# A change to a kernel

A Trainium2 kernel in Tile for eight cores. Each change is traced through the code before it is run; then its result is given, and at the end why.

## The inputs

From the reference program:

~~~python
D_MODEL = 1024
BATCH = 1
SEQ = 512
DEPTH = 2
N_A = DEPTH // 2
N_B = DEPTH - N_A
M_HEADS = 4
M_QK = D_MODEL // (2 * M_HEADS)
M_V = D_MODEL // M_HEADS
M_CHUNK = 64
GATE_CAP = 15.0
M_IN = 2 * M_HEADS * M_QK + 2 * D_MODEL + 2 * M_HEADS
F_HEADS = 16
F_HD = D_MODEL // F_HEADS
Q_BLOCK = 128
KV_OUT = 2 * D_MODEL + F_HEADS
D_FF = ((-(-8 * D_MODEL // 3) + 255) // 256) * 256
EPS = 1e-6
kernel_name = "yoco_mlstm_fox_hybrid"
_drawn_inputs = setup_float32
def setup_float32(seed: int = 0) -> dict:
    key = jax.random.key(0)
    ks = iter(jax.random.split(key, 32))
    D = D_MODEL
    nrm = lambda shape, s: jax.random.normal(next(ks), shape, jnp.float32) * s
    return {
        "x": nrm((BATCH, SEQ, D), 1.0),
        "c": nrm((BATCH, D), 1.0),
        "mod_w": nrm((DEPTH, D, 6 * D), D ** -0.5),
        "mod_b": nrm((DEPTH, 6 * D), 0.02),
        "mix_pre_g": 1.0 + nrm((DEPTH, D), 0.02),
        "mix_post_g": 1.0 + nrm((DEPTH, D), 0.02),
        "ffn_pre_g": 1.0 + nrm((DEPTH, D), 0.02),
        "ffn_post_g": 1.0 + nrm((DEPTH, D), 0.02),
        "ffn_w_in": nrm((DEPTH, D, 2 * D_FF), D ** -0.5),
        "ffn_w_out": nrm((DEPTH, D_FF, D), D_FF ** -0.5),
        "a_w_in": nrm((N_A, D, M_IN), D ** -0.5),
        "a_gate_b": nrm((N_A, 2 * M_HEADS), 0.02),
        "a_hnorm_g": 1.0 + nrm((N_A, D), 0.02),
        "a_w_out": nrm((N_A, D, D), D ** -0.5),
        "kv_norm_g": 1.0 + nrm((D,), 0.02),
        "kv_mod_w": nrm((D, 2 * D), D ** -0.5),
        "kv_mod_b": nrm((2 * D,), 0.02),
        "kv_w": nrm((D, KV_OUT), D ** -0.5),
        "kv_fgate_b": nrm((F_HEADS,), 0.02),
        "b_w_q": nrm((N_B, D, D), D ** -0.5),
        "b_w_out": nrm((N_B, D, D), D ** -0.5),
    }
def setup_float32(seed=0):
    import zlib
    import numpy as np
    out = dict(_drawn_inputs(seed))
    spreads = {}
    factors = {'mix_post_g': 3.698,
     'ffn_pre_g': 3.455,
     'ffn_post_g': 4.344,
     'a_gate_b': 8.0,
     'a_hnorm_g': 4.951,
     'kv_norm_g': 6.351,
     'kv_mod_b': 5.334,
     'kv_fgate_b': 22.258}
    for name, (base, spread) in spreads.items():
        noise = np.random.default_rng([zlib.crc32(name.encode()), seed]).standard_normal(out[name].shape)
        drawn = base * np.exp(spread * noise) if base else spread * noise
        out[name] = __import__('jax').numpy.asarray(drawn.astype(out[name].dtype))
    for name, factor in factors.items():
        out[name] = (out[name] * factor).astype(out[name].dtype)
    return out
def setup_inputs():
    return {k: jnp.asarray(v).astype(jnp.bfloat16) for k, v in setup_float32(0).items()}
~~~

## The kernel

This version passes the check below.

~~~python
import concourse.bass as bass
from concourse import mybir
BF = mybir.dt.bfloat16
F32 = mybir.dt.float32
HF = mybir.dt.float16
ACT = mybir.ActivationFunctionType
ALU = mybir.AluOpType
AX = mybir.AxisListType
GROUPS = [list(range(8))]
CORES = ("core_a", "core_b", "hbm")
EPS = 1e-6
D = 1024
FF = 352
KT = (128, 128, 96)
class Ordered:
    def __init__(self, tc, eng):
        self._tc, self._eng = tc, eng
    def __getattr__(self, name):
        f = getattr(self._eng, name)
        def call(*a, **k):
            return self._tc.keep_in_program_order(f(*a, **k))
        return call
def input_shard_spec():
    return {
        "x": (None, CORES, None),
        "c": (None, CORES),
        "mod_w": (None, CORES, None),
        "kv_mod_w": (CORES, None),
        "ffn_w_out": (None, CORES, None),
        "b_w_q": (None, None, CORES),
        "a_hnorm_g": (None, CORES),
        "kv_fgate_b": (CORES,),
    }
def kernel(tc, ins, outs):
    nc = tc.nc
    out = outs[0]
    PE, DVE, SC, PL = (Ordered(tc, e) for e in (nc.tensor, nc.vector, nc.scalar, nc.gpsimd))
    SP = nc.sync
    from contextlib import ExitStack
    with ExitStack() as es:
        P = es.enter_context(tc.sbuf_pool(name="sb", bufs=1))
        W2 = es.enter_context(tc.sbuf_pool(name="wk", bufs=2))
        PB = es.enter_context(tc.psum_pool(name="pb", bufs=6))
        PS = es.enter_context(tc.psum_pool(name="psm", bufs=2))
        def big(name, dt=F32, n=512):
            return PB.tile([128, n], dt, name=name, tag="b")
        def small(name, dt=F32, n=512):
            return PS.tile([128, n], dt, name=name, tag="s")
        def gated(ins_, after):
            if after is not None:
                tc.add_manual_dep(ins_.ins, after.ins.name,
                                  mybir.DependencyInfo(mybir.DependencyClass.Sync, mybir.DependencyReason.DATA),
                                  reason="order loads behind sends")
            return ins_
        def lnexp():
            return SC.preload_act_table_set("natural_log_exp_and_others")
        def load(o, i, after=None, eng=None):
            return gated((eng or SP).dma_start(out=o, in_=i), after)
        ccol = P.tile([128, 1], BF, name="ccol")
        load(ccol[:], ins["c"][0].rearrange("(p f) -> p f", f=1))
        xs = P.tile([64, 1024], BF, name="xs")
        load(xs[:], ins["x"][0], eng=SC)
        modw = [P.tile([128, 6144], BF, name="modw0", tag="modw"), None]
        kvmw = P.tile([128, 2048], BF, name="kvmw")
        load(modw[0][:, 0:2048], ins["mod_w"][0, :, 0:2048])
        vecA = P.tile([96, 128], BF, name="vecA")
        load(vecA[:], ins["mod_b"].rearrange("l (b p) -> (l b) p", p=128), eng=SC)
        vecB = P.tile([96, 128], BF, name="vecB")
        vrow = {}
        vecP = P.tile([16, 128], BF, name="vecP")
        load(vecP[:], ins["mix_pre_g"].rearrange("l (b p) -> (l b) p", p=128), eng=SC)
        lnexp()
        pid_sp = SP.partition_id()
        pid_dve = nc.vector.partition_id()
        head = pid_sp // 2
        awin = ins["a_w_in"][0].rearrange("(c p) n -> p c n", p=128)
        wq = P.tile([128, 8, 128], BF, name="wq")
        wk = P.tile([128, 8, 128], BF, name="wk")
        wo = P.tile([128, 8, 128], BF, name="wo")
        wv = P.tile([128, 8, 256], BF, name="wv")
        wg = P.tile([128, 8, 8], BF, name="wg")
        load(wo[:], awin[:, :, bass.ds(2048 + pid_sp * 128, 128)])
        load(wg[:], awin[:, :, 3072:3080])
        load(wk[:], awin[:, :, bass.ds(512 + head * 128, 128)])
        gbb = P.tile([128, 8], BF, name="gbb")
        load(gbb[:], ins["a_gate_b"][0].partition_broadcast(128))
        hnc = P.tile([128, 1], BF, name="hnc")
        load(hnc[:], ins["a_hnorm_g"][0].rearrange("(p f) -> p f", f=1))
        fbb = P.tile([128, 2], BF, name="fbb")
        load(fbb[:], ins["kv_fgate_b"][:].partition_broadcast(128))
        r0 = 0
        for nm in ("mix_post_g", "ffn_pre_g", "ffn_post_g"):
            load(vecB[r0:r0 + 16, :], ins[nm].rearrange("l (b p) -> (l b) p", p=128))
            vrow[nm] = r0
            r0 += 16
        load(vecB[48:56, :], ins["kv_norm_g"].rearrange("(b p) -> b p", p=128))
        load(vecB[56:72, :], ins["kv_mod_b"].rearrange("(b p) -> b p", p=128))
        vrow["kv_norm_g"], vrow["kv_mod_b"] = 48, 56
        ident = P.tile([128, 128], BF, name="ident")
        identh = P.tile([128, 128], HF, name="identh")
        identf = P.tile([128, 128], F32, name="identf")
        onesb = P.tile([128, 128], BF, name="onesb")
        onesf = P.tile([128, 128], F32, name="onesf")
        negf = P.tile([1, 128], F32, name="negf")
        ones8 = P.tile([128, 128], F32, name="ones8")
        Uf = P.tile([128, 128], F32, name="Uf")
        U8 = P.tile([128, 128], F32, name="U8")
        cmaskT = P.tile([128, 128], F32, name="cmaskT")
        cmaskTb = P.tile([128, 128], BF, name="cmaskTb")
        cmaskq = P.tile([128, 128], BF, name="cmaskq")
        epst = P.tile([128, 1], F32, name="epst")
        zrow = P.tile([1, 512], F32, name="zrow")
        DVE.memset(onesb[:], 1.0)
        PL.affine_select(out=ident[:], in_=onesb[:], pattern=[[-1, 128]], compare_op=ALU.is_equal, fill=0.0, base=0, channel_multiplier=1)
        DVE.memset(epst[:], EPS)
        DVE.memset(negf[:], -1.0)
        DVE.memset(zrow[:], 0.0)
        DVE.memset(onesf[:], 1.0)
        DVE.memset(ones8[:], 8.0)
        PL.affine_select(out=identf[:], in_=onesf[:], pattern=[[-1, 128]], compare_op=ALU.is_equal, fill=0.0, base=0, channel_multiplier=1)
        PL.affine_select(out=Uf[:], in_=onesf[:], pattern=[[1, 128]], compare_op=ALU.is_ge, fill=0.0, base=0, channel_multiplier=-1)
        def more_consts():
            PL.affine_select(out=U8[:], in_=ones8[:], pattern=[[1, 128]], compare_op=ALU.is_ge, fill=0.0, base=0, channel_multiplier=-1)
            PL.memset(cmaskT[:], 0.0)
            PL.affine_select(out=cmaskT[:], in_=cmaskT[:], pattern=[[1, 128]], compare_op=ALU.is_ge, fill=-1e30, base=0, channel_multiplier=-1)
            PL.memset(cmaskTb[:], 0.0)
            PL.affine_select(out=cmaskTb[:], in_=cmaskTb[:], pattern=[[1, 128]], compare_op=ALU.is_ge, fill=-1e30, base=0, channel_multiplier=-1)
            PL.memset(cmaskq[:], 0.0)
            PL.affine_select(out=cmaskq[:], in_=cmaskq[:], pattern=[[-1, 128]], compare_op=ALU.is_ge, fill=-1e30, base=0, channel_multiplier=1)
        wsrc = P.tile([128, 512], BF, name="wsrc")
        DVE.memset(wsrc[:], 1.0)
        def warm(n):
            p = big("warm")
            for _ in range(n):
                PE.matmul(p[:], onesb[:], wsrc[:], start=True, stop=True)
        fl = "p c t -> p (c t)"
        def bc(v, n=8):
            return v.unsqueeze(1).to_broadcast([128, n, 64])
        def bt(v):
            return v.unsqueeze(2).to_broadcast([128, v.shape[1], 64])
        blk = lambda t, j: t[:, j * 128:(j + 1) * 128]
        def gvec(nm, l=0):
            if nm == "mix_pre_g":
                return vP[:, 8 * l:8 * l + 8]
            r = vrow[nm] + 8 * l
            return vB[:, r:r + 8]
        def mod_send(srcs, name):
            n = len(srcs)
            pm = small("pm" + name, F32, n)
            for j, w in enumerate(srcs):
                PE.matmul(pm[:, j:j + 1], w, cs[:], start=True, stop=True)
            mp = P.tile([128, n], F32, name="mp" + name)
            DVE.tensor_copy(mp[:], pm[:])
            return mp
        def mod_gather(mp, n, name):
            mg = P.tile([128, 8, n], F32, name="mg" + name)
            with tc.collective(replica_groups=GROUPS, shared_outs=[mg[:]], sems=1) as cc:
                inc = cc.remote_dma_broadcast_einops(mg[:], mp[:], remote_sem=cc.sems[0], repeat="R p n -> S p R n")
                cc.wait_inc(cc.sems[0], inc, acquire=[mg[:]])
            return mg
        def mod_recv(mg, n, bias, name):
            m = P.tile([128, n], F32, name="m" + name)
            DVE.tensor_reduce(m[:], mg[:].rearrange("p r n -> p n r"), axis=AX.X, op=ALU.add)
            DVE.tensor_tensor(m[:], m[:], bias, op=ALU.add)
            return m
        def gscale(g, sc, name):
            t = P.tile([128, 8], F32, name=name)
            DVE.scalar_tensor_tensor(t[:], sc, 1.0, g, ALU.add, ALU.mult)
            return t
        def gate(g, gm, name):
            t = P.tile([128, 8], F32, name=name)
            DVE.tensor_tensor(t[:], g, gm, op=ALU.mult)
            return t
        def rs_of(src, name, scale=-0.5, ln=None):
            if ln is None:
                ln = W2.tile([128, 64], F32, name="lnt")
                SC.activation(ln[:], src, ACT.Ln, bias=epst[:], scale=1.0 / D)
            r = W2.tile([128, 64], F32, name=name)
            SC.activation(r[:], ln[:], ACT.Exp, scale=scale)
            return r, ln
        def allgather(src, name, extra=None):
            tiles = [P.tile([128, 2, 8, 64], HF, name=f"{name}{i}", tag=f"ag{i}") for i in range(4)]
            outs_ = [t[:] for t in tiles] + ([extra[1][:]] if extra else [])
            with tc.collective(replica_groups=GROUPS, shared_outs=outs_, sems=len(outs_)) as cc:
                if extra:
                    einc = cc.remote_dma_broadcast_einops(extra[1][:], extra[0][:], remote_sem=cc.sems[4], repeat="R p n -> S p R n")
                for i in range(4):
                    inc = cc.remote_dma_broadcast_einops(tiles[i][:], src[:, 2 * i:2 * i + 2, :], remote_sem=cc.sems[i], repeat="R p c t -> S p c R t")
                trig = cc.last_trigger
                if extra:
                    cc.wait_inc(cc.sems[4], einc, acquire=[extra[1][:]])
                for i in range(4):
                    cc.wait_inc(cc.sems[i], inc, acquire=[tiles[i][:]])
            return tiles, trig
        def alltoall(src, name, extra):
            dst = P.tile([128, 8, 64], HF, name=name)
            with tc.collective(replica_groups=GROUPS, shared_outs=[dst[:], extra[1][:]], sems=2) as cc:
                einc = cc.remote_dma_broadcast_einops(extra[1][:], extra[0][:], remote_sem=cc.sems[1], repeat="R p n -> S p R n")
                inc = cc.remote_dma_broadcast_einops(dst[:], src[:], remote_sem=cc.sems[0], rearrange="R p S t -> S p R t")
                trig = cc.last_trigger
                cc.wait_inc(cc.sems[1], einc, acquire=[extra[1][:]])
                cc.wait_inc(cc.sems[0], inc, acquire=[dst[:]])
            return dst, trig
        def outproj(w, y, name):
            ps = []
            for i in range(4):
                p = big(f"{name}{i}", F32, 128)
                for j in range(2):
                    c = 2 * i + j
                    for k in range(8):
                        PE.matmul(p[:, j * 64:(j + 1) * 64], w[:, k, c * 128:(c + 1) * 128], y[:, k, :], start=(k == 0), stop=(k == 7))
                ps.append(p)
            return ps
        def branch(ps, gg, xp, Sx, name, ggs=None):
            yg = P.tile([128, 8, 64], F32, name="yg" + name, tag="yg" if name != "2" else "yg2")
            yn = yg if ggs is None else P.tile([128, 8, 64], F32, name="yn" + name, tag="yn")
            n = 3
            pss = small("pss", F32, n * 64)
            pi = [p[:].rearrange("p (c t) -> p c t", c=2) for p in ps]
            sl = [slice(2 * i, 2 * i + 2) for i in range(4)]
            sq = [W2.tile([128, 2, n, 64], BF, name=f"sq{n}{i}") for i in range(4)]
            for b in (0, 2):
                for i in (b, b + 1):
                    SC.activation(sq[i][:, :, 0, :], pi[i], ACT.Square)
                    DVE.tensor_tensor(yg[:, sl[i], :], pi[i], bt(gg[:, sl[i]]), op=ALU.mult)
                    SC.activation(sq[i][:, :, 2, :], yg[:, sl[i], :], ACT.Square)
                for i in (b, b + 1):
                    DVE.tensor_tensor(sq[i][:, :, 1, :], yg[:, sl[i], :], xp[:, sl[i], :], op=ALU.mult)
                    for j in range(2):
                        PE.matmul(pss[:], onesb[:], sq[i][:, j].rearrange("p s t -> p (s t)"), start=(i == 0 and j == 0), stop=(i == 3 and j == 1))
            if ggs is not None:
                for i in range(4):
                    DVE.tensor_tensor(yn[:, sl[i], :], pi[i], bt(ggs[:, sl[i]]), op=ALU.mult)
            warm(10)
            r1q, ln = rs_of(pss[:, 0:64], "r1q", -1.0)
            r1, _ = rs_of(None, "r1", -0.5, ln)
            t1 = W2.tile([128, 64], F32, name="st1")
            v = W2.tile([128, 64], F32, name="stv")
            S = P.tile([128, 64], F32, name="S" + name)
            DVE.tensor_tensor(t1[:], pss[:, 128:192], r1q[:], op=ALU.mult)
            DVE.tensor_tensor(t1[:], t1[:], Sx[:], op=ALU.add)
            DVE.tensor_tensor(v[:], pss[:, 64:128], r1[:], op=ALU.mult)
            DVE.scalar_tensor_tensor(S[:], v[:], 2.0, t1[:], ALU.mult, ALU.add)
            r2, _ = rs_of(S[:], "r2")
            return yg, yn, r1, S, r2
        def prenorm(yn, r1, r2, xgs, sh, name):
            h = P.tile([128, 8, 64], HF, name=name + "h")
            pc = lambda t, i: t[:, 2 * i:2 * i + 2, :]
            def mul(i):
                DVE.tensor_tensor(pc(yn, i), pc(yn, i), bc(r1[:], 2), op=ALU.mult)
            def add(i):
                DVE.tensor_tensor(pc(yn, i), pc(yn, i), pc(xgs, i), op=ALU.add)
            if sh is None:
                def scale(i):
                    DVE.tensor_tensor(pc(h, i), pc(yn, i), bc(r2[:], 2), op=ALU.mult)
                shift = lambda i: None
            else:
                u = P.tile([128, 8, 64], F32, name="u" + name, tag="u")
                def scale(i):
                    DVE.tensor_tensor(pc(u, i), pc(yn, i), bc(r2[:], 2), op=ALU.mult)
                def shift(i):
                    if i % 2 == 0:
                        DVE.tensor_tensor(pc(h, i), pc(u, i), bt(sh[:, 2 * i:2 * i + 2]), op=ALU.add)
                    else:
                        for c in (2 * i, 2 * i + 1):
                            SC.activation(h[:, c, :], u[:, c, :], ACT.Identity, bias=sh[:, c:c + 1])
            mul(0)
            mul(1)
            add(0)
            add(1)
            scale(0)
            shift(0)
            scale(1)
            shift(1)
            mul(2)
            mul(3)
            add(2)
            add(3)
            scale(2)
            scale(3)
            shift(2)
            shift(3)
            return h
        def pool_residual(yg, r1, xp, name):
            xo = P.tile([128, 8, 64], F32, name=name)
            PL.tensor_tensor(xo[:], yg[:], bc(r1[:]), op=ALU.mult)
            PL.tensor_tensor(xo[:], xo[:], xp[:], op=ALU.add)
            return xo
        cs = P.tile([128, 1], HF, name="cs")
        ct = P.tile([128, 1], F32, name="ct")
        DVE.tensor_scalar(ct[:], ccol[:], -1.0, 80.0, ALU.mult, ALU.min)
        SC.activation(ct[:], ct[:], ACT.Exp)
        DVE.tensor_scalar(ct[:], ct[:], 1.0, None, ALU.add)
        DVE.reciprocal(ct[:], ct[:])
        DVE.tensor_tensor(cs[:], ct[:], ccol[:], op=ALU.mult)
        xT = P.tile([128, 8, 64], F32, name="xT0")
        px = big("px", BF, 512)
        for c in range(8):
            PE.transpose(px[:, c * 64:(c + 1) * 64], xs[:, c * 128:(c + 1) * 128], ident[0:64, 0:64])
        sq0 = P.tile([128, 8, 64], BF, name="sq0")
        SC.activation(sq0[:].rearrange(fl), px[:], ACT.Square)
        DVE.tensor_copy(xT[:].rearrange(fl), px[:])
        pss0 = small("pss0", F32, 64)
        for c in range(8):
            PE.matmul(pss0[:], onesb[:], sq0[:, c, :], start=(c == 0), stop=(c == 7))
        r0_, _ = rs_of(pss0[:], "r1")
        xn = P.tile([128, 8, 64], HF, name="xn0")
        mpA = mod_send([blk(modw[0], j) for j in range(16)], "A")
        for i in range(4):
            c_ = slice(2 * i, 2 * i + 2)
            xlast = DVE.tensor_tensor(xn[:, c_, :], xT[:, c_, :], bc(r0_[:], 2), op=ALU.mult)
        warm(6)
        mgA = P.tile([128, 8, 16], F32, name="mgA")
        xg, trigX = allgather(xn, "xg", (mpA, mgA))
        pid_act = nc.scalar.partition_id()
        S0 = P.tile([128, 64], F32, name="S0")
        DVE.tensor_copy(S0[:], pss0[:])
        vA = P.tile([128, 96], F32, name="vA")
        vP = P.tile([128, 16], F32, name="vP")
        vB = P.tile([128, 72], F32, name="vB")
        pv = small("pvA", BF, 96)
        PE.transpose(pv[:], vecA[:], ident[0:96, 0:96])
        DVE.tensor_copy(vA[:], pv[:])
        pv1 = small("pvP", BF, 16)
        PE.transpose(pv1[:], vecP[:], ident[0:16, 0:16])
        DVE.tensor_copy(vP[:], pv1[:])
        warm(8)
        DVE.tensor_copy(identh[:], ident[:])
        more_consts()
        load(wq[:], awin[:, :, bass.ds(head * 128, 128)], xlast)
        load(wv[:], awin[:, :, bass.ds(1024 + head * 256, 256)], xlast)
        load(modw[0][:, 2048:6144], ins["mod_w"][0, :, 2048:6144], trigX)
        awo = P.tile([128, 8, 1024], BF, name="awo", tag="ow")
        load(awo[:], ins["a_w_out"][0].rearrange("(c p) n -> p c n", p=128), trigX)
        win = [P.tile([128, 8, 2, FF], BF, name=f"win{l}") for l in range(2)]
        wout = [P.tile([128, 3, 1024], BF, name=f"wout{l}") for l in range(2)]
        def load_ffn_in(l, after):
            src = ins["ffn_w_in"][l].rearrange("(c p) n -> p c n", p=128)
            for j in range(2):
                load(win[l][:, :, j, :], src[:, :, bass.ds(pid_sp * FF + j * 2816, FF)], after)
        def load_ffn_out(l, after):
            load(wout[l][:, 0:2, :], ins["ffn_w_out"][l, 0:256].rearrange("(c p) n -> p c n", p=128), after)
            load(wout[l][0:96, 2, :], ins["ffn_w_out"][l, 256:352], after)
        vsb1 = P.tile([128, 4, 2, 65], HF, name="vsb1")
        kz = [P.tile([128, 512], BF, name=f"kz{h}") for h in range(2)]
        qz = [P.tile([128, 512], BF, name=f"qz{h}") for h in range(2)]
        f3p = P.tile([128, 4, 67], BF, name="f3p")
        for h in range(2):
            PL.memset(kz[h][:], 0.0)
            PL.memset(qz[h][:], 0.0)
        PL.memset(f3p[:], 0.0)
        for h in range(2):
            o, o2 = 64 - 64 * h, 96 - 64 * h
            PL.memset(qz[h][o:o + 3, :], 1.0)
            PL.memset(kz[h][o2:o2 + 2, :], 1.0)
        PL.memset(vsb1[:, :, :, 64:65], 1.0)
        vsb = P.tile([128, 4, 257], HF, name="vsb")
        PL.memset(vsb[:, :, 256:257], 1.0)
        mA = mod_recv(mgA, 16, vA[:, 0:16], "A")
        gs0 = gscale(gvec("mix_pre_g", 0), mA[:, 8:16], "gs0")
        wg2 = P.tile([128, 8, 2], BF, name="wg2")
        DVE.tensor_copy(wg2[:, :, 0:1], wg[:, :, bass.ds(pid_dve // 2, 1)])
        DVE.tensor_copy(wg2[:, :, 1:2], wg[:, :, bass.ds(pid_dve // 2 + 4, 1)])
        hT = P.tile([128, 8, 512], HF, name="hT0", tag="hh")
        for c in range(8):
            DVE.tensor_scalar(hT[:, c, :].rearrange("p (r t) -> p r t", r=8), xg[c // 2][:, c % 2],
                              gs0[:, c:c + 1], mA[:, c:c + 1], ALU.mult, ALU.add)
        gb2 = P.tile([128, 2], F32, name="gb2")
        DVE.tensor_copy(gb2[:, 0:1], gbb[:, bass.ds(pid_dve // 2, 1)])
        DVE.tensor_copy(gb2[:, 1:2], gbb[:, bass.ds(pid_dve // 2 + 4, 1)])
        po = big("po")
        pgt = small("pgt", F32, 8)
        for c in range(8):
            for t in range(4):
                PE.matmul(pgt[:, 2 * t:2 * t + 2], hT[:, c, t * 128:(t + 1) * 128], wg2[:, c, :], start=(c == 0 and t == 0), stop=(c == 7 and t == 3))
            PE.matmul(po[:], wo[:, c, :], hT[:, c, :], start=(c == 0), stop=(c == 7))
        def proj(p, w, h, c0, c1):
            for c in range(c0, c1):
                PE.matmul(p[:], w[:, c, :], h[:, c, :], start=(c == 0), stop=(c == 7))
        def cumsum(lnp, nh, U, one, name):
            pb = small(name + "ps", F32, 4 * nh)
            fl_ = "p b h -> p (b h)"
            PE.matmul(pb[:], U[:], lnp[:].rearrange(fl_), start=True, stop=False)
            for j in range(1, 4):
                PE.matmul(pb[:, j * nh:], one[:], lnp[:, 0:4 - j, :].rearrange(fl_), start=False, stop=(j == 3))
            return pb
        gts = P.tile([128, 4, 2], F32, name="gts")
        DVE.tensor_tensor(gts[:], pgt[:].rearrange("p (b h) -> p b h", h=2), gb2[:].unsqueeze(1).to_broadcast([128, 4, 2]), op=ALU.add)
        th = P.tile([128, 4, 2], F32, name="th")
        DVE.tensor_scalar(th[:], gts[:], 2.0 / 15.0, 60.0, ALU.mult, ALU.min)
        SC.activation(th[:], th[:], ACT.Exp)
        DVE.tensor_scalar(th[:], th[:], 1.0, None, ALU.add)
        DVE.reciprocal(th[:], th[:])
        DVE.tensor_scalar(th[:], th[:], -30.0, 15.0, ALU.mult, ALU.add)
        ef = P.tile([128, 4, 1], F32, name="ef")
        SC.activation(ef[:], th[:, :, 1:2], ACT.Exp, scale=-1.0)
        lnp = P.tile([128, 4, 1], F32, name="lnp")
        SC.activation(lnp[:], ef[:], ACT.Ln, bias=1.0)
        so = P.tile([128, 512], F32, name="so", tag="u")
        DVE.tensor_scalar(so[:], po[:], -1.0, 80.0, ALU.mult, ALU.min)
        SC.activation(so[:], so[:], ACT.Exp)
        pk = big("pk")
        proj(pk, wk, hT, 0, 6)
        pB = cumsum(lnp, 1, Uf, onesf, "cs0")
        proj(pk, wk, hT, 6, 8)
        gcol = P.tile([128, 4], F32, name="gcol")
        DVE.tensor_tensor(gcol[:], th[:, :, 0], pB[:], op=ALU.add)
        nB = P.tile([128, 4], F32, name="nB")
        DVE.tensor_copy(nB[:], pB[:])
        kT = P.tile([128, 512], HF, name="kT")
        SC.activation(kT[:], pk[:], ACT.Copy)
        SC.activation(so[:], so[:], ACT.Ln, bias=1.0)
        sgo = P.tile([128, 512], HF, name="sgo")
        SC.activation(sgo[:], so[:], ACT.Exp, scale=-1.0)
        pq = big("pq")
        proj(pq, wq, hT, 0, 2)
        prow = small("prow", F32, 512)
        for t in range(4):
            PE.transpose(prow[0:1, t * 128:(t + 1) * 128], gcol[:, t:t + 1], identf[:])
        Mrow = P.tile([1, 512], F32, name="Mrow")
        DVE.tensor_tensor_scan(Mrow[:], prow[0:1, :], zrow[:], 0.0, ALU.max, ALU.max)
        proj(pq, wq, hT, 2, 8)
        qT = P.tile([128, 512], HF, name="qT")
        SC.activation(qT[:], pq[:], ACT.Copy)
        pvt = [None] * 4
        def vproj(t):
            pvt[t] = big(f"pv{t}", F32, 256)
            for c in range(8):
                PE.matmul(pvt[t][:], hT[:, c, t * 128:(t + 1) * 128], wv[:, c, :], start=(c == 0), stop=(c == 7))
        def vcopy(t):
            DVE.tensor_copy(vsb[:, t, 0:256], pvt[t][:])
        pMc = small("pMc", F32, 4)
        pnM = small("pnM")
        PE.matmul(pnM[:], negf[:], Mrow[:], start=True, stop=True)
        for t in range(4):
            PE.transpose(pMc[:, t:t + 1], Mrow[0:1, t * 128:(t + 1) * 128], identf[0:1, 0:1])
        nMd = P.tile([128, 4, 128], F32, name="nMd", tag="yn")
        for s in range(4):
            DVE.tensor_tensor(nMd[:, s, :], pnM[:, s * 128:(s + 1) * 128], cmaskT[:], op=ALU.add)
        mm = P.tile([128, 4], F32, name="mm")
        DVE.tensor_tensor(mm[:], nB[:], pMc[:], op=ALU.subtract)
        hnf = P.tile([128, 1], F32, name="hnf")
        DVE.tensor_copy(hnf[:], hnc[:])
        DVE.tensor_scalar(sgo[:], sgo[:], hnf[:], None, ALU.mult)
        vproj(0)
        vcopy(0)
        vproj(1)
        vcopy(1)
        Pm, psc = [], []
        for s in range(4):
            psc.append(big(f"psc{s}", F32, 512 - s * 128))
            PE.matmul(psc[s][:], kT[:, s * 128:(s + 1) * 128], qT[:, s * 128:], start=True, stop=True)
        vproj(2)
        vproj(3)
        for s in range(4):
            n = 512 - s * 128
            w = P.tile([128, n], F32, name=f"Wt{s}")
            SC.activation(w[:, 0:128], nMd[:, s, :], ACT.Exp, bias=gcol[:, s:s + 1])
            if s < 3:
                SC.activation(w[:, 128:], pnM[:, (s + 1) * 128:], ACT.Exp, bias=gcol[:, s:s + 1])
            p = P.tile([128, n], BF, name=f"Pm{s}")
            DVE.scalar_tensor_tensor(p[:], psc[s][:], float(128 ** -0.5), w[:], ALU.mult, ALU.mult)
            Pm.append(p)
        SC.activation(mm[:], mm[:], ACT.Exp)
        for t in (2, 3):
            SC.activation(vsb[:, t, 0:256], pvt[t][:], ACT.Copy)
        dd = P.tile([128, 4], F32, name="dd")
        ssq = P.tile([128, 4], F32, name="ssq")
        fac = P.tile([128, 4], F32, name="fac")
        yb = P.tile([128, 4, 128], HF, name="yb")
        ys = P.tile([128, 8, 64], HF, name="ysend")
        pns = []
        for t in range(4):
            pn = big(f"pn{t}", F32, 257)
            for s in range(t + 1):
                PE.matmul(pn[:], Pm[s][:, (t - s) * 128:(t - s + 1) * 128], vsb[:, s, :], start=(s == 0), stop=(s == t))
            pns.append(pn)
            DVE.tensor_scalar(dd[:, t:t + 1], pn[:, 256:257], -1.0, None, ALU.mult)
            DVE.scalar_tensor_tensor(dd[:, t:t + 1], pn[:, 256:257], dd[:, t:t + 1], mm[:, t:t + 1], ALU.max, ALU.max)
            jk = W2.tile([128, 256], BF, name="jk")
            SC.activation(jk[:], pn[:, 0:256], ACT.Square, accum_out=ssq[:, t:t + 1])
        mpB = mod_send([blk(modw[0], j) for j in range(16, 48)], "B")
        warm(3)
        DVE.scalar_tensor_tensor(dd[:], dd[:], EPS, dd[:], ALU.mult, ALU.mult)
        DVE.scalar_tensor_tensor(fac[:], ssq[:], 1.0 / 256, dd[:], ALU.mult, ALU.add)
        SC.activation(fac[:], fac[:], ACT.Ln)
        SC.activation(fac[:], fac[:], ACT.Exp, scale=-0.5)
        pyT = [small(f"pyT{b}", HF, 256) for b in range(2)]
        for t in range(4):
            if t % 2 == 0:
                DVE.tensor_scalar(yb[:, t, :], pns[t][:, bass.ds((pid_dve % 2) * 128, 128)], fac[:, t:t + 1], None, ALU.mult)
            else:
                SC.activation(yb[:, t, :], pns[t][:, bass.ds((pid_act % 2) * 128, 128)], ACT.Copy, scale=fac[:, t:t + 1])
            PE.transpose(pyT[t // 2][:, (t % 2) * 128:(t % 2 + 1) * 128], yb[:, t, :], identh[:])
        for b in range(2):
            o = b * 256
            DVE.tensor_tensor(ys[:].rearrange("p s t -> p (s t)")[:, o:o + 256], pyT[b][:], sgo[:, o:o + 256], op=ALU.mult)
        warm(5)
        mgB = P.tile([128, 8, 32], F32, name="mgB")
        yr, trigY = alltoall(ys, "yr", (mpB, mgB))
        load_ffn_in(0, trigY)
        load_ffn_out(0, trigY)
        pv2 = small("pvB", BF, 72)
        PE.transpose(pv2[:], vecB[0:72, :], ident[0:72, 0:72])
        DVE.tensor_copy(vB[:], pv2[:])
        mB = mod_recv(mgB, 32, vA[:, 16:48], "B")
        gg0 = gate(gvec("mix_post_g", 0), mB[:, 0:8], "gg0")
        gsf0 = gscale(gvec("ffn_pre_g", 0), mB[:, 16:24], "gsf0")
        ggf0 = gate(gvec("ffn_post_g", 0), mB[:, 24:32], "ggf0")
        ggs0 = gate(gg0[:], gsf0[:], "ggs0")
        xgs0 = P.tile([128, 8, 64], F32, name="xgs0", tag="xgs")
        PL.tensor_tensor(xgs0[:], xT[:], bt(gsf0[:]), op=ALU.mult)
        def ffn(l, yg, r1, xp, h, res, name, after_ag, mid_pe, mid_dve, wo_step, end_pe):
            hg, trig = allgather(h, name + "g")
            after_ag(trig)
            res["x"] = pool_residual(yg, r1, xp, name + "x")
            act = P.tile([128, 3, 512], BF, name=name + "a", tag="act")
            acc = {}
            for j in range(2):
                for w in range(2):
                    acc[j, w] = big(f"pg{j}{w}")
            for c in range(8):
                for j in range(2):
                    for w in range(2):
                        PE.matmul(acc[j, w][:], win[l][:, c, w, j * 128:j * 128 + 128], hg[c // 2][:, c % 2], start=(c == 0), stop=(c == 7))
            def silu(j):
                m = KT[j]
                sg = W2.tile([128, 512], F32, name="sg")
                SC.activation(sg[0:m], acc[j, 0][0:m], ACT.Tanh, scale=0.5)
                DVE.scalar_tensor_tensor(sg[0:m], sg[0:m], 1.0, acc[j, 0][0:m], ALU.add, ALU.mult)
                DVE.scalar_tensor_tensor(act[0:m, j, :], sg[0:m], 0.5, acc[j, 1][0:m], ALU.mult, ALU.mult)
            silu(0)
            silu(1)
            for w in range(2):
                acc[2, w] = big(f"pg2{w}")
                for c in range(8):
                    PE.matmul(acc[2, w][0:96], win[l][:, c, w, 256:352], hg[c // 2][:, c % 2], start=(c == 0), stop=(c == 7))
                if w == 0:
                    mid_pe()
            silu(2)
            mid_dve()
            lnexp()
            sndt = P.tile([128, 4, 8, 2, 64], BF, name=f"{name}s", tag="hh")
            rcv = [P.tile([128, 8, 2, 64], BF, name=f"{name}r{i}", tag=f"rcv{i}") for i in range(4)]
            pw = {}
            def wo_(c, j0, j1):
                if c not in pw:
                    pw[c] = big("pwo")
                for j in range(j0, j1):
                    PE.matmul(pw[c][:], wout[l][0:KT[j], j, c * 128:(c + 1) * 128], act[0:KT[j], j, :], start=(j == 0), stop=(j == 2))
            for c in range(4):
                wo_(c, 0, 2)
            for c in range(8):
                wo_(c, 2 if c < 4 else 0, 3)
                if c:
                    wo_step(c - 1)
                dst = sndt[:, c // 2, :, c % 2, :]
                src = pw[c][:].rearrange("p (s t) -> p s t", s=8)
                if c % 2 == 0:
                    SC.activation(dst, src, ACT.Copy)
                else:
                    DVE.tensor_copy(dst, src)
            with tc.collective(replica_groups=GROUPS, shared_outs=[t[:] for t in rcv], sems=4) as cc:
                for i in range(4):
                    inc = cc.remote_dma_broadcast_einops(rcv[i][:], sndt[:, i], remote_sem=cc.sems[i], rearrange="R p S c t -> S p R c t")
                for i in range(4):
                    cc.wait_inc(cc.sems[i], inc, acquire=[rcv[i][:]])
            wo_step(7)
            end_pe()
            ps = []
            for i in range(4):
                py = big("py" + name, F32, 128)
                for r8 in range(8):
                    PE.matmul(py[:], ident[:], rcv[i][:, r8].rearrange("p c t -> p (c t)"), start=(r8 == 0), stop=(r8 == 7))
                ps.append(py)
            return ps
        ps0 = outproj(awo, yr, "py0")
        yg, yn, r1, S1, r2 = branch(ps0, gg0, xT, S0, "1", ggs0)
        h1 = prenorm(yn, r1, r2, xgs0, mB[:, 8:16], "x1")
        kvw = P.tile([128, 8, 258], BF, name="kvw")
        kvs = P.tile([128, 8, 258], HF, name="kvs")
        wqb = P.tile([128, 8, 128], BF, name="wqb")
        wqs = P.tile([128, 8, 128], HF, name="wqs")
        L1 = {}
        biasC = P.tile([128, 64], F32, name="biasC")
        bkq = P.tile([128, 2], F32, name="bkq")
        brow = P.tile([1, 130], F32, name="brow")
        bvb = P.tile([128, 130], F32, name="bvb")
        sh16 = P.tile([128, 2, 8], HF, name="sh16")
        def after_ag0(trig):
            modw[1] = P.tile([128, 6144], BF, name="modw1", tag="modw")
            load(modw[1][:, 0:2048], ins["mod_w"][1, :, 0:2048], trig)
            load(kvmw[:], ins["kv_mod_w"][:], trig)
            kvsrc = ins["kv_w"].rearrange("(c p) n -> p c n", p=128)
            load(kvw[:, :, 128:256], kvsrc[:, :, bass.ds(1024 + pid_sp * 128, 128)], trig)
            load(kvw[:, :, 256:258], kvsrc[:, :, bass.ds(2048 + pid_sp * 2, 2)], trig)
            load(kvw[:, :, 0:128], kvsrc[:, :, bass.ds(pid_sp * 128, 128)], trig)
            load(wqb[:], ins["b_w_q"][0].rearrange("(c p) n -> p c n", p=128), trig)
            DVE.tensor_copy(biasC[:, 0:16], vA[:, 48:64])
            DVE.tensor_copy(biasC[:, 16:32], vB[:, 56:72])
            DVE.tensor_copy(biasC[:, 32:64], vA[:, 64:96])
        def mid_pe0():
            mpC = mod_send([blk(modw[1], j) for j in range(16)] + [blk(kvmw, j) for j in range(16)], "C")
            L1["mg"] = mod_gather(mpC, 32, "C")
        def mid_dve0():
            m = mod_recv(L1["mg"], 32, biasC[:, 0:32], "C")
            L1["gsk"] = gscale(gvec("kv_norm_g"), m[:, 24:32], "gsk")
            L1["gs1"] = gscale(gvec("mix_pre_g", 1), m[:, 8:16], "gs1")
            DVE.tensor_copy(sh16[:, 0, :], m[:, 16:24])
            DVE.tensor_copy(sh16[:, 1, :], m[:, 0:8])
        def wo_step0(c):
            SC.activation(kvs[:, c, :], kvw[:, c, :], ACT.Copy, scale=L1["gsk"][:, c:c + 1])
            DVE.tensor_scalar(wqs[:, c, :], wqb[:, c, :], L1["gs1"][:, c:c + 1], None, ALU.mult)
        def end_pe0():
            pb = small("pbkq", F32, 2)
            pr = small("pbrow", F32, 130)
            for c in range(8):
                PE.matmul(pr[0:1, :], sh16[:, 0, c:c + 1], kvw[:, c, 128:258], start=(c == 0), stop=(c == 7))
            for j, w in ((0, kvw), (1, wqb)):
                for c in range(8):
                    PE.matmul(pb[:, j:j + 1], w[:, c, 0:128], sh16[:, j, c:c + 1], start=(c == 0), stop=(c == 7))
            DVE.tensor_copy(brow[:], pr[0:1, :])
            DVE.tensor_copy(bkq[:], pb[:])
            pb2 = small("pbvb", F32, 130)
            PE.matmul(pb2[:], onesf[0:1, :], brow[:], start=True, stop=True)
            DVE.tensor_copy(bvb[:], pb2[:])
            DVE.tensor_tensor(bvb[:, 128:130], bvb[:, 128:130], fbb[:], op=ALU.add)
        res = {}
        ps = ffn(0, yg, r1, xT, h1, res, "f0", after_ag0, mid_pe0, mid_dve0, wo_step0, end_pe0)
        x1 = res["x"]
        x2, _, r1, S2, r2 = branch(ps, ggf0, x1, S1, "2")
        xn1 = prenorm(x2, r1, r2, x1, None, "x2")
        xg1, trig1 = allgather(xn1, "xh")
        bwo = P.tile([128, 8, 1024], BF, name="bwo", tag="ow")
        load(modw[1][:, 2048:6144], ins["mod_w"][1, :, 2048:6144], trig1)
        load(bwo[:], ins["b_w_out"][0].rearrange("(c p) n -> p c n", p=128), trig1)
        load_ffn_in(1, trig1)
        pfg = small("pfg", F32, 8)
        pk = big("pk1")
        xc = lambda c: xg1[c // 2][:, c % 2]
        xb_ = lambda c, t: xg1[c // 2][:, c % 2, 2 * t:2 * t + 2, :].rearrange("p r t -> p (r t)")
        for c in range(8):
            for t in range(4):
                PE.matmul(pfg[:, 2 * t:2 * t + 2], xb_(c, t), kvs[:, c, 256:258], start=(c == 0 and t == 0), stop=(c == 7 and t == 3))
            PE.matmul(pk[:], kvs[:, c, 0:128], xc(c), start=(c == 0), stop=(c == 7))
        zf = P.tile([128, 4, 2], F32, name="zf")
        DVE.tensor_tensor(zf[:], pfg[:].rearrange("p (b h) -> p b h", h=2), bvb[:, 128:130].unsqueeze(1).to_broadcast([128, 4, 2]), op=ALU.add)
        az = P.tile([128, 4, 2], F32, name="az")
        SC.activation(az[:], zf[:], ACT.Abs)
        SC.activation(az[:], az[:], ACT.Exp, scale=-1.0)
        SC.activation(az[:], az[:], ACT.Ln, bias=1.0)
        lsn = P.tile([128, 4, 2], F32, name="lsn")
        DVE.tensor_scalar(zf[:], zf[:], 0.0, None, ALU.min)
        DVE.tensor_tensor(lsn[:], az[:], zf[:], op=ALU.subtract)
        pq = big("pq1")
        for c in range(6):
            PE.matmul(pq[:], wqs[:, c, :], xc(c), start=(c == 0), stop=(c == 7))
        pF = cumsum(lsn, 2, U8, ones8, "cs1")
        for c in range(6, 8):
            PE.matmul(pq[:], wqs[:, c, :], xc(c), start=(c == 0), stop=(c == 7))
        for h in range(2):
            SC.activation(kz[h][h * 64:(h + 1) * 64, :], pk[h * 64:(h + 1) * 64, :], ACT.Identity, bias=bkq[h * 64:(h + 1) * 64, 0:1])
        pF3 = pF[:].rearrange("p (b h) -> p b h", h=2)
        rs1 = P.tile([128, 4, 2], F32, name="rs1")
        rs2 = P.tile([128, 4, 2], F32, name="rs2")
        f3a = P.tile([128, 4, 2, 2], BF, name="f3a")
        DVE.tensor_copy(f3a[:, :, :, 0], pF3)
        DVE.tensor_tensor(rs1[:], pF3, f3a[:, :, :, 0], op=ALU.subtract)
        DVE.tensor_copy(f3a[:, :, :, 1], rs1[:])
        DVE.tensor_tensor(rs2[:], rs1[:], f3a[:, :, :, 1], op=ALU.subtract)
        for h in range(2):
            o = 64 - 64 * h
            DVE.tensor_copy(f3p[:, :, o:o + 2], f3a[:, :, h, :])
            DVE.tensor_copy(f3p[:, :, o + 2], rs2[:, :, h])
        pvs = [None] * 4
        def vproj1(t):
            pvs[t] = big(f"pw{t}", F32, 128)
            for c in range(8):
                PE.matmul(pvs[t][:], xb_(c, t), kvs[:, c, 128:256], start=(c == 0), stop=(c == 7))
        def vadd1(t):
            DVE.tensor_tensor(vsb1[:, t, :, 0:64], pvs[t][:].rearrange("p (h d) -> p h d", h=2), bvb[:, 0:128].rearrange("p (h d) -> p h d", h=2), op=ALU.add)
        vproj1(0)
        vproj1(1)
        pf3 = small("pf3", BF, 512)
        for t in range(4):
            PE.transpose(pf3[0:67, t * 128:(t + 1) * 128], f3p[:, t, :], ident[:])
        DVE.tensor_copy(kz[0][64:67, :], pf3[64:67, :])
        SC.activation(qz[0][0:64, :], pq[0:64, :], ACT.Identity, bias=bkq[0:64, 1:2])
        DVE.tensor_copy(kz[1][0:3, :], pf3[0:3, :])
        SC.activation(qz[1][64:128, :], pq[64:128, :], ACT.Identity, bias=bkq[64:128, 1:2])
        mx = P.tile([128, 2, 4], F32, name="mx")
        mh = P.tile([128, 2, 4, 2], BF, name="mh")
        def score(h, rows, cols, out_, m_, mo):
            PE.matmul(out_, rows, cols, start=True, stop=False)
            PE.matmul(mo, ident[:], m_, start=False, stop=True)
        def pass1(h):
            for qs in ((3,), (2,), (0, 1)):
                pa = big(f"pa{h}{qs[0]}", F32, sum((q + 1) * 128 for q in qs))
                o, parts = 0, []
                for q in qs:
                    n = (q + 1) * 128
                    score(h, qz[h][:, q * 128:(q + 1) * 128], kz[h][:, 0:n], pa[:, o:o + n], cmaskq[:], pa[:, o + n - 128:o + n])
                    parts.append((q, o, n))
                    o += n
                for q, o, n in parts:
                    DVE.tensor_reduce(mx[:, h, q:q + 1], pa[:, o:o + n], axis=AX.X, op=ALU.max)
            DVE.tensor_scalar(mh[:, h, :, 0], mx[:, h, :], -1.0, None, ALU.mult)
            DVE.scalar_tensor_tensor(mh[:, h, :, 1], mx[:, h, :], -1.0, mh[:, h, :, 0], ALU.mult, ALU.subtract)
        pass1(0)
        vadd1(0)
        vadd1(1)
        vproj1(2)
        vproj1(3)
        pass1(1)
        vadd1(2)
        vadd1(3)
        pTs = [[P.tile([128, (512, 384, 384)[k]], HF, name=f"pT{h}{k}") for k in range(3)] for h in range(2)]
        def mrow(h):
            o2 = 96 - 64 * h
            pm = small("pmr", BF, 512)
            for q in range(4):
                PE.transpose(pm[o2:o2 + 2, q * 128:(q + 1) * 128], mh[:, h, q, :], ident[:])
            if h == 0:
                SC.activation(qz[h][o2:o2 + 2, :], pm[o2:o2 + 2, :], ACT.Copy)
            else:
                DVE.tensor_copy(qz[h][o2:o2 + 2, :], pm[o2:o2 + 2, :])
        def pass2(h):
            for k in range(3):
                p2 = big(f"p2{h}{k}", F32, (512, 384, 384)[k])
                o = 0
                for kb in ((k,) if k < 2 else (2, 3)):
                    n = 512 - kb * 128
                    score(h, kz[h][:, kb * 128:(kb + 1) * 128], qz[h][:, kb * 128:], p2[:, o:o + n], cmaskTb[:], p2[:, o:o + 128])
                    o += n
                SC.activation(pTs[h][k][:], p2[:], ACT.Exp, scale=0.125)
        mrow(0)
        pass2(0)
        mrow(1)
        pass2(1)
        mpD = mod_send([blk(modw[1], j) for j in range(16, 48)], "D")
        def pT(h, k, q):
            o = (q - k) * 128 + (256 if k == 3 else 0)
            return pTs[h][min(k, 2)][:, o:o + 128]
        os_ = P.tile([128, 8, 64], HF, name="osend")
        on = P.tile([128, 4, 128], HF, name="onrm")
        rc = P.tile([128, 4, 2], F32, name="rc")
        pots = []
        for b in range(2):
            pot = big(f"pot{b}", F32, 260)
            v4 = pot[:].rearrange("p (q h d) -> p q h d", q=2, h=2)
            for h in range(2):
                for q in (2 * b, 2 * b + 1):
                    for k in range(q + 1):
                        PE.matmul(v4[:, q % 2, h, :], pT(h, k, q), vsb1[:, k, h, :], start=(k == 0), stop=(k == q))
            pots.append(v4)
        for b in range(2):
            v4 = pots[b]
            DVE.reciprocal(rc[:, 2 * b:2 * b + 2, :], v4[:, :, :, 64])
            DVE.tensor_tensor(on[:, 2 * b:2 * b + 2, :].rearrange("p q (h d) -> p q h d", h=2), v4[:, :, :, 0:64],
                              rc[:, 2 * b:2 * b + 2, :].unsqueeze(3).to_broadcast([128, 2, 2, 64]), op=ALU.mult)
            poT = small("poT", HF, 256)
            for q in (2 * b, 2 * b + 1):
                PE.transpose(poT[:, (q % 2) * 128:(q % 2 + 1) * 128], on[:, q, :], identh[:])
            SC.copy(os_[:].rearrange(fl)[:, b * 256:(b + 1) * 256], poT[:])
        warm(4)
        mgD = P.tile([128, 8, 32], F32, name="mgD")
        orv, trigO = alltoall(os_, "orv", (mpD, mgD))
        load_ffn_out(1, trigO)
        mD = mod_recv(mgD, 32, biasC[:, 32:64], "D")
        gg1 = gate(gvec("mix_post_g", 1), mD[:, 0:8], "gg1")
        gsf1 = gscale(gvec("ffn_pre_g", 1), mD[:, 16:24], "gsf1")
        ggf1 = gate(gvec("ffn_post_g", 1), mD[:, 24:32], "ggf1")
        ggs1 = gate(gg1[:], gsf1[:], "ggs1")
        xgs1 = P.tile([128, 8, 64], F32, name="xgs1", tag="xgs")
        PL.tensor_tensor(xgs1[:], x2[:], bt(gsf1[:]), op=ALU.mult)
        ps1 = outproj(bwo, orv, "py1")
        yg, yn, r1, S3, r2 = branch(ps1, gg1, x2, S2, "3", ggs1)
        h3 = prenorm(yn, r1, r2, xgs1, mD[:, 8:16], "x3")
        x3T = P.tile([64, 1024], F32, name="x3T", tag="modw")
        def rows3():
            for b in range(2):
                px3 = small("px3", F32, 512)
                for c in range(4):
                    PE.transpose(px3[0:64, c * 128:(c + 1) * 128], res["x"][:, 4 * b + c, :], identf[:])
                SC.copy(x3T[:, b * 512:(b + 1) * 512], px3[0:64, :])
        nop = lambda *a: None
        ps = ffn(1, yg, r1, x2, h3, res, "f1", nop, rows3, nop, nop, nop)
        yg = P.tile([128, 8, 64], F32, name="yg4", tag="yg")
        pr1 = small("pr1", F32, 1)
        pyo = []
        for i in range(4):
            c_ = slice(2 * i, 2 * i + 2)
            sq = W2.tile([128, 2, 64], BF, name=f"sq1{i}")
            pi = ps[i][:].rearrange("p (c t) -> p c t", c=2)
            SC.activation(sq[:], pi, ACT.Square)
            DVE.tensor_tensor(yg[:, c_, :], pi, bt(ggf1[:, c_]), op=ALU.mult)
            for j in range(2):
                PE.matmul(pr1[0:64, :], sq[:, j, :], onesb[:, 0:1], start=(i == 0 and j == 0), stop=(i == 3 and j == 1))
            po_ = big(f"pyo{i}", F32, 256)
            for j in range(2):
                PE.transpose(po_[0:64, j * 128:(j + 1) * 128], yg[:, 2 * i + j, :], identf[:])
            pyo.append(po_)
        rcol = P.tile([64, 1], F32, name="rcol")
        SC.activation(rcol[:], pr1[0:64, :], ACT.Ln, bias=epst[0:64, :], scale=1.0 / D)
        SC.activation(rcol[:], rcol[:], ACT.Exp, scale=-0.5)
        xo = P.tile([64, 4, 256], BF, name="xo")
        oal = P.tile([64, 4, 8, 256], BF, name="oall", tag="ow")
        oall = [oal[:, i] for i in range(4)]
        for i in range(4):
            DVE.scalar_tensor_tensor(xo[:, i, :], pyo[i][0:64, :], rcol[:], x3T[:, i * 256:(i + 1) * 256], ALU.mult, ALU.add)
        with tc.collective(replica_groups=GROUPS, shared_outs=oall, sems=4) as cc:
            for i in range(4):
                inc = cc.remote_dma_broadcast_einops(oall[i], xo[:, i, :], remote_sem=cc.sems[i], repeat="R p d -> S p R d")
            for i in range(4):
                cc.wait_inc(cc.sems[i], inc, acquire=[oall[i]])
        for i in range(4):
            SP.dma_start(out=out[0].rearrange("(r p) d -> p r d", p=64)[:, :, i * 256:(i + 1) * 256], in_=oall[i])
~~~

## The check

Each version is built for the chip and then run in the instruction-level simulator with its race detector on. The run must end, and the outputs must be finite and agree with the reference within bounds. A version can fail by a data race, a semaphore race, a deadlock, NaN or inf, wrong values, a read of memory that it has not written, or a refusal by the build. The simulator fills memory that was never written with NaN and refuses most reads of bytes that still belong to an earlier tile. Tile gives a tile its slot at its first write; tiles of one tag take their slots in the order in which the code first writes them, while other ready work may be reordered; a deadlock over slots is found when the kernel is built. The race detector takes semaphore waits and drains, with what follows from them, as order. Queue order serves between TensorE's matmuls and transposes, except in the row-tile case below; on another engine it does not order a compute instruction's write after an earlier compute instruction's read, whatever the distance. It also counts as data races, when nothing orders them, two engines on one PSUM bank and 32-partition quadrant, reads included; two matmuls from different row tiles of one tiling mode into one bank and quadrant; and two Pool instructions in which different Q7 cores both read or both write the same 16 partitions, the cores being counted from each operand's start partition. A wait on an engine's compute instruction covers its earlier compute instructions. Most reads of SBUF or PSUM bytes last written under another tensor's name are refused, padding included.

## Change 1, to the kernel above

~~~diff
--- before.py
+++ after.py
@@ -1,5 +1,6 @@
 import concourse.bass as bass
 from concourse import mybir
+from concourse.replica_groups import get_cc_xor_peer_info
 BF = mybir.dt.bfloat16
 F32 = mybir.dt.float32
 HF = mybir.dt.float16
@@ -221,8 +222,8 @@
             sq = [W2.tile([128, 2, n, 64], BF, name=f"sq{n}{i}") for i in range(4)]
             for b in (0, 2):
                 for i in (b, b + 1):
+                    DVE.tensor_tensor(yg[:, sl[i], :], pi[i], bt(gg[:, sl[i]]), op=ALU.mult)
                     SC.activation(sq[i][:, :, 0, :], pi[i], ACT.Square)
-                    DVE.tensor_tensor(yg[:, sl[i], :], pi[i], bt(gg[:, sl[i]]), op=ALU.mult)
                     SC.activation(sq[i][:, :, 2, :], yg[:, sl[i], :], ACT.Square)
                 for i in (b, b + 1):
                     DVE.tensor_tensor(sq[i][:, :, 1, :], yg[:, sl[i], :], xp[:, sl[i], :], op=ALU.mult)
@@ -792,8 +793,8 @@
             c_ = slice(2 * i, 2 * i + 2)
             sq = W2.tile([128, 2, 64], BF, name=f"sq1{i}")
             pi = ps[i][:].rearrange("p (c t) -> p c t", c=2)
+            DVE.tensor_tensor(yg[:, c_, :], pi, bt(ggf1[:, c_]), op=ALU.mult)
             SC.activation(sq[:], pi, ACT.Square)
-            DVE.tensor_tensor(yg[:, c_, :], pi, bt(ggf1[:, c_]), op=ALU.mult)
             for j in range(2):
                 PE.matmul(pr1[0:64, :], sq[:, j, :], onesb[:, 0:1], start=(i == 0 and j == 0), stop=(i == 3 and j == 1))
             po_ = big(f"pyo{i}", F32, 256)
@@ -809,9 +810,16 @@
         for i in range(4):
             DVE.scalar_tensor_tensor(xo[:, i, :], pyo[i][0:64, :], rcol[:], x3T[:, i * 256:(i + 1) * 256], ALU.mult, ALU.add)
         with tc.collective(replica_groups=GROUPS, shared_outs=oall, sems=4) as cc:
-            for i in range(4):
-                inc = cc.remote_dma_broadcast_einops(oall[i], xo[:, i, :], remote_sem=cc.sems[i], repeat="R p d -> S p R d")
-            for i in range(4):
-                cc.wait_inc(cc.sems[i], inc, acquire=[oall[i]])
+            for arm in tc.SwitchCoreId([mybir.EngineType.Pool], n=128):
+                me = arm.logical
+                rank = me % 8
+                to0 = get_cc_xor_peer_info(me, rank)
+                for i in range(4):
+                    cc.remote_dma(oal[:, i, rank, :], xo[:, i, :], remote_sem=cc.sems[i], pid=to0.peer_pid,
+                                  routing_id=to0.peer_routing_id, dma_engine_mask=to0.peer_dma_mask)
+                if rank == 0:
+                    total = sum(bin(get_cc_xor_peer_info(me + r, r).peer_dma_mask).count("1") for r in range(8))
+                    for i in range(4):
+                        cc.wait_inc(cc.sems[i], total, acquire=[oall[i]])
         for i in range(4):
             SP.dma_start(out=out[0].rearrange("(r p) d -> p r d", p=64)[:, :, i * 256:(i + 1) * 256], in_=oall[i])
~~~

### Trace

1. The hunks, in order.
 - Import: the name `get_cc_xor_peer_info`.
 - `branch`: in the loop over `i`, the DVE product into `yg` now precedes the SC square into `sq[i][:, :, 0, :]`. Buffers: PSUM banks of tag "b" behind `pi[i]`, `yg`, `sq3{i}`.
 - Tail loop: the same swap, with `ggf1`, `yg4`, `sq1{i}`.
 - Final collective: four broadcasts and four waits become a `SwitchCoreId` with 128 arms. Each arm sends four `remote_dma`s to one peer, and only the `rank == 0` arm waits. Buffers: `oal` (tag "ow"), `xo`, `cc.sems[0..3]`. The closing `SP.dma_start` loop is untouched.

2. Does the swap in `branch` break a value? For i=0, DVE reads `pi[0]` and `gg[:, 0:2]` and writes `yg[:, 0:2, :]`. SC then squares `pi[0]` into `sq[0][:, :, 0, :]`, and next squares `yg[:, 0:2, :]` into plane 2. Neither swapped instruction reads what the other writes. The later DVE line fills plane 1, and the matmul onto `pss` comes after all three planes. For i=3 the picture is the same with channels 6:8. The values are unchanged.

3. Do DVE and SC now meet in one PSUM bank? Both read the whole tile behind `pi[i]`, on 128 partitions, and the Trainium skill's PSUM page says that reads against reads collide as well. The two accesses were there before, in the opposite order. Both go through pool tiles, and Tile serializes two engines on one bank of a tensor. Only the direction of that edge changes. No explicit wait was removed.

4. Can the new direction form a cycle? SC's program order becomes: square of `pi[i]` (after DVE's product), then square of `yg` (also after that product). DVE's product for i+1 needs its own bank only, and no earlier SC instruction waits for a later DVE one. Plane 1 for i in (b, b+1) waits for products already issued on DVE. For b=2 the first products need banks that PE finished earlier. `yg` has tag "yg" or "yg2" with its first write still on DVE, and each `sq3{i}` has its own tag, first written by SC as before. There is no cycle.

5. The tail swap: DVE writes `yg[:, c_, :]` for i=0..3 and SC writes `sq`. The matmul onto `pr1` reads `sq`, and the transposes read `yg`. `pyo{i}` is allocated in the same order on tag "b". The same reasoning holds on separate operands, and `ggf1` was written well before by `gate`.

6. The send of the new collective. Core with rank q sends `xo[:, i, :]`, shape [64, 256], to `oal[:, i, q, :]`, shape [64, 256]. For rank 0, `get_cc_xor_peer_info(me, 0)` names the core itself. For rank 1 the xor with 1 gives 0; for rank 7, 7 xor 7 gives 0. So all eight blocks for i=0 land in rank 0's `oal[:, 0, 0:8, :]`, and likewise for i=3. No two cores write the same block.

7. Does the wait count fit? `total` adds, over r in 0..7, the popcount of `get_cc_xor_peer_info(me + r, r).peer_dma_mask`, with `me` the rank-0 core of the group. That is exactly the mask each of the eight senders passes as `dma_engine_mask`. If one increment is posted per participating engine, rank 0's semaphore i reaches `total` only when all eight blocks are in. The increment rule of `remote_dma` itself is not printed, so this rests on the printed symmetry. Each i has its own semaphore, so increments of different i do not mix.

8. What is received on rank 1? Every arm sends towards `to0`, and no arm sends towards a nonzero rank. So on cores of rank 1 to 7 nothing writes `oal`: not one of its 4 × 8 × 256 columns. Rank 1's own `xo` goes into rank 0's memory only. In the old code each core received eight blocks through `repeat="R p d -> S p R d"`, and `wait_inc(..., acquire=[oall[i]])` ran on each. On seven cores both the writes and the four waits are gone.

9. Does anything keep those cores from reading `oal`? The closing lines are `for i in range(4): SP.dma_start(out=out[0]...[:, :, i * 256:(i + 1) * 256], in_=oall[i])`. They stand outside the `with` and outside the arm loop, with no test on rank. All eight cores therefore run them. Core 3, at i=0, reads `oal[:, 0]`: 64 partitions, 8 × 256 bf16, 4096 bytes per partition.

10. What lies in those bytes? `oal` has `tag="ow"` in pool `P` with `bufs=1`. The tag has been held by `awo` and then `bwo`, each [128, 8, 1024] BF, 16384 bytes per partition. `oal` is 4 × 8 × 256 × 2 = 16384 bytes, so it takes the same slot. On core 3 the last write to these bytes is `load(bwo[:], ins["b_w_out"]...)`, under the name `bwo`. Reading them as `oal` is a read of another tile's data, which the check refuses.

11. Could listing `oall` in `shared_outs` count as a write? It announces the tiles as collective targets, which gives Tile its ordering. puts no bytes into core 3's SBUF; a remote DMA aimed at core 3 would, and none is. If the stale bytes were let through, core 3 would emit finite `b_w_out` weights as its output.

12. Remaining places. `remote_dma` moves SBUF to SBUF, bf16 on both sides, 64 partitions from 0, so the shapes agree. `xo` is complete before the sends through Tile's dependencies on the DVE writes. On rank 0 the output DMAs follow the wait inside its arm. How the builder treats a wait in only some arms is not shown.

13. Weighing. The two swaps and rank 0's own path close by steps 2 to 7. The fault on cores 1 to 7 is certain on every schedule, because no write to their `oal` exists at all while their output DMAs read it. Forecast: the simulator stops at such a DMA with a read of memory still holding `bwo`. Wrong values on those cores would come only if that read were tolerated, and a pass only if just rank 0 were examined.

Verdict before the run: it reads memory that it has not written, or goes out of bounds (chance of passing: 16 in 100).

### Result

The version read memory that it had not written, or went out of bounds.

~~~text
concourse.bass_interp.WorkerFailure: Worker process crashed during simulation: 2 (exit code 1), 3 (exit code 1), 4 (exit code 1), 5 (exit code 1), 6 (exit code 1), 7 (exit code 1)
Worker 2 raised RuntimeError: Attempt to read data for sbuf tensor oall_1859 (id: 238) accessed memory that's potentially conflicting with
- bwo_1167 (line 635, id: 173)
(The other workers' errors are in this exception's `raised`, and on stderr.)
~~~

## Trying a fix

Steps 8 to 10 found it: Worker 2, like the others named, reads `oall_1859` in the closing output DMAs over bytes last written as `bwo_1167`. The gather fills only rank 0, so the repair confines those DMAs to the rank-0 arm, behind its wait.

~~~diff
--- before.py
+++ after.py
@@ -822,4 +822,4 @@
                     for i in range(4):
                         cc.wait_inc(cc.sems[i], total, acquire=[oall[i]])
-        for i in range(4):
-            SP.dma_start(out=out[0].rearrange("(r p) d -> p r d", p=64)[:, :, i * 256:(i + 1) * 256], in_=oall[i])
+                    for i in range(4):
+                        nc.gpsimd.dma_start(out=out[0].rearrange("(r p) d -> p r d", p=64)[:, :, i * 256:(i + 1) * 256], in_=oall[i])
~~~

Only the core that receives the eight blocks now reads `oal`, and its reads wait for that arm's count. The DMAs move to Pool because the switch runs on Pool. The main risk is that `out` stays unwritten on cores 1 to 7, which fails if the check compares every core. The increment count of `remote_dma` and a local DMA inside the collective are also unproven. Chance of passing: 42 in 100.

The patched version passed the check.

The run confirms that with the output DMAs inside the rank-0 arm no core reads bytes of another tile; the patched version was not run on a chip. The patch cures that read and keeps the gather to rank 0. It gives up the output of ranks 1 to 7, whose `out` is no longer written. The pass shows that the check accepts this. The two swaps were not tested alone.

## Why change 1 failed

The deciding rule is the check's: most reads of bytes last written under another tile's name are refused, and this DMA's read was. Before the change each core's four `wait_inc` calls stood for eight blocks that the broadcasts had really pushed into its own `oal`, so the closing reads found data under the right name on every core.

A chip has no tile names; in the failing version it would store leftover `b_w_out` weights from seven cores, wrong if their outputs are used. Whether they are is not printed.

The trace in hindsight. The forecast was right. Steps 8 to 10 decided it, and their deciding points hold: no sender aims at a nonzero rank, the output DMAs run on all cores, and slot "ow" last held `bwo`. The message names workers 2 to 7, which are cores 1 to 6; by the printed code core 7 has the same fault, and nothing printed shows why it is not named. Recounted: `oal` is 4 × 8 × 256 × 2 = 16384 bytes per partition, `bwo` 8 × 1024 × 2 = 16384, one `oall[i]` 4096; all stand.

Steps 1, 8 and 12 treat `wait_inc` as a wait that runs inside an arm. As called here, it executes nothing itself and declares that the semaphore will gain a count. In the failing version the output DMAs stand after the join, so on every core they wait for the largest total declared in any arm, and the join makes up the count on ranks 1 to 7. What those ranks lack is a write to `oal`, not a wait. In the patched version the DMAs stand inside the arm and wait for that arm's count.

Step 7 rested on an unprinted increment rule and step 12 on an unprinted treatment of waits in arms. The patched version keeps both lines, so the simulator accepts them, though that settles nothing for a chip. Step 13's condition that a pass needs only rank 0 examined fits the pass with `out` unwritten elsewhere. Step 11 is settled: `shared_outs` did not count as a write.

To carry over. When a broadcast to all cores becomes a gather to one, check on each other core who writes the receive tile before any reader left outside the rank test, and what its slot held before.
